# A change to a kernel

A Trainium2 kernel in raw Bass. Each change is traced through the code before it is run; then its result is given, and at the end why.

## The inputs

From the reference program:

~~~python
D_MODEL = 2048
BATCH = 1
SEQ = 256
DEPTH = 1
POOL_WIDTH = D_MODEL // 2
POOL_WINDOWS = (2, 4, 8, 16)
POOL_GROUP = POOL_WIDTH // len(POOL_WINDOWS)
LRU_WIDTH = D_MODEL // 2
LRU_HEADS = 8
LRU_HEAD_DIM = LRU_WIDTH // LRU_HEADS
CONV_WIDTH = 4
LRU_C = 8.0
MIX_WIDTH = POOL_WIDTH + LRU_WIDTH
IN_PROJ_WIDTH = POOL_WIDTH + 2 * LRU_WIDTH
PEER_HEADS = 8
PEER_N_KEYS = 128
PEER_N_EXPERTS = PEER_N_KEYS * PEER_N_KEYS
PEER_D_KEY = 256
PEER_HALF = PEER_D_KEY // 2
PEER_TOPK = 16
PEER_CHUNK = 128
EPS = 1e-6
CHUNK = 64
Q_BLOCK = 128
SB_HEADS = 8
SB_HEAD_DIM = 128
D_SB = SB_HEADS * SB_HEAD_DIM
D_CONV = D_MODEL // 2
CONV_WIDTH_2 = 31
D_FF = 4 * D_MODEL
IN_SPLITS = (D_SB, D_SB, D_SB, D_CONV, D_CONV, D_MODEL, D_MODEL)
D_IN = sum(IN_SPLITS)
_drawn_inputs = setup_inputs
def setup_inputs(seed=0):
    out = dict(first_inputs(seed))
    for name, value in second_inputs(seed + 1).items():
        if name != "x":
            out[name + "_2"] = value
    return out
def setup_inputs(seed=0):
    import zlib
    import numpy as np
    out = dict(_drawn_inputs(seed))
    spreads = {}
    factors = {'pool_b': 3.428,
     'gate_a_b': 22.026,
     'gate_x_b': 21.4,
     'g_pre_mix_2': 3.081,
     'g_conv_ln_2': 46.533,
     'b_conv_ln_2': 44.447,
     'g_post_mix_2': 10.321,
     'g_pre_mlp_2': 32.573,
     'g_post_mlp_2': 62.31,
     'b_in_2': 4.02,
     'b_dw_2': 5.443}
    for name, (base, spread) in spreads.items():
        noise = np.random.default_rng([zlib.crc32(name.encode()), seed]).standard_normal(out[name].shape)
        drawn = base * np.exp(spread * noise) if base else spread * noise
        out[name] = __import__('jax').numpy.asarray(drawn.astype(out[name].dtype))
    for name, factor in factors.items():
        out[name] = (out[name] * factor).astype(out[name].dtype)
    return out
~~~

## The kernel

This version passes the check below. Parts that the changes do not touch are left out, as marked.

~~~python
from contextlib import ExitStack
import concourse.bass as bass
from concourse import mybir
from concourse.alu_op_type import AluOpType as ALU
F32 = mybir.dt.float32
F32R = mybir.dt.float32r
BF16 = mybir.dt.bfloat16
U32 = mybir.dt.uint32
ACT = mybir.ActivationFunctionType
AX = mybir.AxisListType
T = 256
NRAW = 8
NW = 7
# ... lines 14 to 23 left out
CI, CTRI, CONE, CIOTA, CRC, CEND = 0, 128, 256, 384, 512, 576
N = 544
LX, PL, GT, OT, WQ = 0, 8, 16, 24, 40
KEPT = 8
UB = [56 + 16 * c for c in range(KEPT)] + [56 + 32 * c for c in range(KEPT, 8)]
VB = [56 + 16 * KEPT + 16 * c for c in range(KEPT)] + [b + 16 for b in UB[KEPT:]]
F0, SG, MG, YO = 312, 352, 384, 400
# ... lines 31 to 37 stand in the diff
def stage_of(u):
    if u < PL:
        return "lx", u, 0
    if u < GT:
        return "pl", u - PL, 0
    if u < OT:
        return "gt", u - GT, 0
    if u < WQ:
        return "ot", u - OT, 0
    if u < UB[0]:
# ... lines 48 to 63 left out
    c, j = divmod(u - M0, 32)
    return ("up", j, c) if j < 16 else ("dn", j - 16, c)
STAGE = [stage_of(u) for u in range(N)]
HALVES = []
for _u in range(N):
    if _u in GROUPS:
        HALVES += [(_u + _n, _p) for _p in range(2) for _n in range(GROUPS[_u])]
    elif _u not in INSIDE:
        HALVES += [(_u, 0), (_u, 1)]
NH = len(HALVES)
# ... lines 74 to 80 stand in the diff
for _u in range(N):
    _n[_u in SCALE_V] += STAGE[_u][0] in ("lx", "pl", "gt", "wq", "u", "gb", "ga", "qkv", "sg")
    SCALED.append(_n[_u in SCALE_V])
TSQ = []
_n = 0
for _u in range(N):
    TSQ.append(_n)
    _n += {"gt": 1, "ot": 1, "wq": 1, "u": 1, "gb": 1, "ga": 1, "qkv": 1, "sg": 1, "mg": 2, "up": 1}.get(STAGE[_u][0], 0)
    if _u == F0 - 1:
        NORM_TS = _n
        _n += 1
MIX = ((0, 1), (1, 2), (2, 4), (4, 6), (6, 8), (8, 10), (10, 12), (12, 14), (14, 16))
MIX_POOL = (4, 7)
MIX_DVE = [n for n in range(len(MIX)) if n not in MIX_POOL]
# ... lines 95 to 105 stand in the diff
ROUTE_AT = {61: ((0, 0),), 62: ((1, 0), (2, 0), (3, 0)), 63: ((0, 1), (1, 1)), 64: ((2, 1), (3, 1), (0, 2)),
            65: ((1, 2), (2, 2), (3, 2)), 66: ((0, 3),), 67: ((1, 3), (2, 3), (3, 3))}
INPUT_AT = {9: (0, 1, 2), 11: (3,)}
BETA_AT = {13: (0,), 15: (1,), 17: (2,), 18: (3,)}
SCAN_AT = {16: (0,), 17: (1,), 18: (2, 3), 19: (4, 5), 20: (6, 7)}
# ... lines 111 to 116 stand in the diff
    if _u >= WQ + 6 and _u % 2 == 0:
        CAND_AT[(_u - WQ - 6) // 2] = len(TOP_AT) + len(CAND_AT)
    if _u == WQ + 4:
# ... lines 120 to 122 left out
AT0 = [F0 + 10 * a + 11 for a in range(4)]
AT_PE, AT_ACT, AT_DVE, AT_POOL = (1, 7, 10), (2, 3, 9, 11), (2, 4, 8), (5, 8)
PAIRED = list(range(F0 + 1, F0 + 5)) + [a + t + 1 for a in AT0 for t in AT_PE] + [SG + 21, SG + 25]
PHASED += [F0 + 5] + [a + t + 2 for a in AT0 for t in (1, 7)] + [AT0[3] + 12, SG + 22, SG + 26]
# ... lines 127 to 134 left out
def build(nc, ins, out):
    ctx = ExitStack()
    with ctx:
# ... lines 138 to 141 left out
        def sem(name):
            return ctx.enter_context(nc.semaphore(name))
# ... lines 144 to 152 left out
        raw, lo = [wts[i][f"raw{i}"] for i in range(NRAW)], [wts[i][f"lo{i}"] for i in range(NRAW)]
        hi = [sb(f"hi{i}", [128, 8, 128], F32R) for i in range(NW)]
        ZA = sb("ZA", [128, 16, 512], F32R)
        X = sb("X", [128, 16, T])
# ... lines 157 to 196 left out
        acc, tQ = [sb(f"acc{i}", [128, T]) for i in range(2)], [sb(f"tQ{i}", [128, T]) for i in range(2)]
        tcol = sb("tcol", [128, 2])
        tA = [sb(f"tA{i}", [128, T]) for i in range(3)]
        tS = [sb(f"tS{i}", [128, T]) for i in range(4)]
        GB = [ps(f"G{i}") for i in range(4)]
        MB = [ps(f"M{i}") for i in range(4)]
        scr = nc.dram_tensor("g_scratch", [128 * 128 * T, 1], F32, kind="Internal").ap()
        hscr = nc.dram_tensor("h_scratch", [KEPT - 2, 128, 16 * T], F32, kind="Internal").ap()
        ident, tri, ones, iota = (con[:, c:c + 128] for c in (CI, CTRI, CONE, CIOTA))
        iota16 = con[:, CIOTA:CIOTA + 16]
        ZB, Y, S1, O, CV, A1, Gc = zb["ZB"], ry["Y"], zb["S1"], ry["O"], ry["CV"], rr["A1"], rr["Gc"]
# ... lines 208 to 218 left out
        def C(name, i=0):
            return col[:, COL0[name] + i:COL0[name] + i + 1]
        def over(r, n):
            return r[:, :].unsqueeze(1).broadcast_to([128, n, T])
        s_raw = [sem(f"s_raw{i}") for i in range(NRAW)]
        s_x = [sem(f"s_x{i}") for i in range(4)]
        s_g1, s_con, s_gw, s_poolw, s_keys, s_mn = (
            sem(n) for n in ("s_g1", "s_con", "s_gw", "s_poolw", "s_keys", "s_mn"))
        s_gz, s_ixa, s_idx = (sem(n) for n in ("s_gz", "s_ixa", "s_idx"))
        s_sc = [sem("s_sc0"), sem("s_sc1")]
        s_hs = [sem(f"s_hs{i}") for i in range(4)]
        s_hr = [sem("s_hr0"), sem("s_hr1")]
# ... lines 231 to 238 stand in the diff
        s_fo, s_pad, s_gpp, s_sqx, s_fs = (
            sem(n) for n in ("s_fo", "s_pad", "s_gpp", "s_sqx", "s_fs"))
        s_spa, s_spd, s_cv, s_gate, s_sg, s_dec, s_sq, s_b0, s_b1, s_scan, s_gel, s_gm = (
            sem(n) for n in ("s_spa", "s_spd", "s_cv", "s_gate", "s_sg", "s_dec", "s_sq", "s_b0", "s_b1", "s_scan", "s_gel", "s_gm"))
        s_tail, s_pmm, s_pd = sem("s_tail"), sem("s_pmm"), sem("s_pd")
        s_xa = sem("s_xa")
# ... lines 245 to 252 stand in the diff
            sem(n) for n in ("s_ucp", "s_sgl", "s_glu", "s_dw", "s_qkv", "s_vtm", "s_vt", "s_qk", "s_zt", "s_spx", "s_spm1", "s_spk", "s_trm", "s_tri", "s_msk", "s_ex", "s_avm", "s_av"))
        s_sig, s_lns, s_lnu, s_lnc, s_lnq, s_lnt, s_lnx, s_sgm, s_sil = (
            sem(n) for n in ("s_sig", "s_lns", "s_lnu", "s_lnc", "s_lnq", "s_lnt", "s_lnx", "s_sgm", "s_sil"))
        s_mg, s_u, s_yg, s_pmd, s_pmp, s_rsd, s_rsp, s_rsq, s_rss, s_rn = (
            sem(n) for n in ("s_mg", "s_u", "s_yg", "s_pmd", "s_pmp", "s_rsd", "s_rsp", "s_rsq", "s_rss", "s_rn"))
        s_rl, s_dy, s_yd, s_last, s_fm, s_fd, s_fp = (
            sem(n) for n in ("s_rl", "s_dy", "s_yd", "s_last", "s_fm", "s_fd", "s_fp"))
        def weights(u, p):
            st, i, c = STAGE[u]
            ks = range(8 * p, 8 * p + 8)
            if st == "lx":
                return ins["w_in"][8 + i, p], ZA, ks
            if st == "pl":
                return ins["w_in"][2 * POOL_G[i // 2] + i % 2, p], ZA, ks
            if st == "gt":
                return ins["w_in"][16 + i, p], ZA, ks
            if st == "ot":
                return ins["w_out"][i, p], ZB, ks if p else OUT_ORDER
            if st == "wq":
                return ins["wq"][i, p], ZA, ks
# ... lines 273 to 279 stand in the diff
                return ins["w_in2"][24 + i, p], ZA, ks
            if st == "qkv":
                return ins["w_in2"][8 * c + i, p], ZA, ks
            if st == "sg":
                return ins["w_in2"][40 + 16 * c + i, p], ZA, ks
            if st == "mg":
                return ins["w_sc"][i, p], ZB, ks
            if st == "yo":
                return ins["w_o"][i, p], ZA, ks
            if st == "up":
                return ins["w_up"][16 * c + i, p], ZA, ks
            return ins["w_down"][i, 2 * c + p], ZB, ks
        def scaled(u):
            return (s_scv if u in SCALE_V else s_scl), SCALED[u]
        def low_of(b):
            return b + 1 - sum(BANK[w] < b for w in NARROW)
        def mixed(n):
            a, b = MIX[n]
            if n in MIX_POOL:
                return U2[:, a:b, :]
            return MB[(1, 2, 0)[MIX_DVE.index(n) % 3]][:, 0:256 * (b - a)].rearrange("p (k t) -> p k t", k=b - a)
# ... lines 301 to 306 stand in the diff
        def sync_program(sp_):
            for h, (u, p) in enumerate(HALVES):
                if h == 3:
# ... lines 310 to 316 stand in the diff
                else:
                    sp_.wait_ge(s_fd, OUT_D.index(n) + 1)
                sp_.dma_start(out[:, 2 * n:2 * n + 2, :], X[:, 2 * n:2 * n + 2, :]).then_inc(s_out, 16)
            sp_.wait_ge(s_out, 128)
        def tensor_program(pe):
            def operand_ready(u, k):
                st, i, c = STAGE[u]
                if u == LX:
                    pe.wait_ge(s_zx, k + 1)
                elif u == OT and k < 8:
                    pe.wait_ge(s_zp, OUT_ORDER.index(k) + 1)
                elif u == OT:
# ... lines 329 to 338 stand in the diff
                    pe.wait_ge(s_zo, k + 1)
                elif u == MG:
                    pe.wait_ge(s_zc, k - 7)
                elif u == YO:
                    pe.wait_ge(s_zm, k + 1)
                elif u == M0:
                    pe.wait_ge(s_zr, MIX_OF[k] + 1)
                elif u in DNB:
                    pe.wait_ge(s_zf, 16 * c + k + 1)
            def weights_ready(h):
                pe.wait_ge(s_lo, h + 1)
# ... lines 350 to 355 stand in the diff
                if u in NARROW:
                    pe.matmul(G[:, 0:256], w, Z[:, k, 0:256], start=first, stop=False, skip_group_check=True)
                    pe.matmul(G[:, 0:256], w, Z[:, k, 256:512], start=False, stop=False, skip_group_check=True)
                else:
                    pe.matmul(G[:, 0:512], w, Z[:, k, :], start=first, stop=False, skip_group_check=True)
            def rest(u, p, n, k, G, last):
                m = pe.matmul(G[:, 0:256], lo[POS[u][p] % NRAW][:, k % 8, :], weights(u, p)[1][:, k, 0:256], start=False,
                              stop=last, skip_group_check=True)
                if n == 7:
                    m.then_inc(s_mm, 1)
# ... lines 366 to 372 left out
            def half(u, p):
# ... lines 374 to 378 left out
                ks = list(enumerate(weights(u, p)[2]))
                x = 0
                for step in rhythm(u, p):
                    for n, k in ks[x:x + step]:
                        operand_ready(u, k)
                        if n == 0:
                            pe.wait_ge(s_hi, POS[u][p] + 1)
                        high(u, p, k, GB[b % 4], n == 0 and start)
                    if x == 0:
                        weights_ready(POS[u][p])
# ... lines 389 to 400 stand in the diff
                                weights_ready(POS[w][p])
                            product(w, p, n, k, GB[BANK[w] % 4], p == 0 and n == 0, p == 1 and n == 7)
            def total(m, a, b=None, sem_a=None, sem_b=None):
                pe.wait_ge(*sem_a)
                t = pe.matmul(MB[m][:, 0:256], ones, a[:, :], start=True, stop=b is None, skip_group_check=True)
                if b is not None:
                    pe.wait_ge(*sem_b)
                    t = pe.matmul(MB[m][:, 0:256], ones, b[:, :], start=False, stop=True, skip_group_check=True)
                return t
            def gates(j):
                M = MB[(j + 1) % 4]
# ... lines 412 to 417 left out
                pe.matmul(M[:, 256:512], ry["gxw"][:, j, :], XC[:, j, :], start=True, stop=True,
                          skip_group_check=True).then_inc(s_gate, 1)
# ... lines 420 to 430 left out
            def scores(i):
                M, S = MB[(14 + i) % 4], tS[TSQ[WQ + i] % 4]
# ... lines 433 to 443 left out
            def attention(a, step):
                h0 = 2 * a
                if step == 0:
# ... lines 447 to 449 left out
                    for h in (h0, h0 + 1):
                        for b in range(2):
                            at = 256 * (h - h0) + 128 * b
                            t = pe.transpose(MB[0][:, at:at + 128], qkv[:, h % 4, 2, 128 * b:128 * b + 128], ident)
                    t.then_inc(s_vtm, 1)
                    for n in range(2):
# ... lines 456 to 461 left out
                        pe.matmul(M[:, 256:384], k[:, 128:256], q[:, 128:256], start=True, stop=True,
                                  skip_group_check=True).then_inc(s_qk, 1)
                if step == 1:
                    pe.wait_ge(s_spk, a + 1)
                    pe.wait_ge(s_vt, a + 1)
                    for n in range(2):
                        M, S = MB[(3, 0)[n]], sp[a % 2]
                        pe.matmul(M[:, 0:256], tri, S[:, n, 0:256], start=True, stop=False, skip_group_check=True)
                        pe.matmul(M[:, 128:256], ones, S[:, n, 256:384], start=False, stop=True, skip_group_check=True)
                        pe.matmul(M[:, 256:384], tri, S[:, n, 256:384], start=True, stop=True,
                                  skip_group_check=True).then_inc(s_trm, 1)
                if step == 2:
                    pe.wait_ge(s_ex, a + 1)
                    pe.wait_ge(s_zt, 2 * a + 1)
                    M, Z = MB[1], zs[a % 2]
                    for n in range(2):
                        v = VT[:, (h0 + n) % 4, :]
                        pe.matmul(M[:, 256 * n:256 * n + 256], v[:, 0:128], Z[:, n, 0:256], start=True, stop=False,
                                  skip_group_check=True)
# ... lines 481 to 483 left out
            def last_norm():
                pair = [GB[(BANK[N - 1] + n + 1) % 4][:, :] for n in range(len(OUT_E))]
                def add(n, src, first):
                    k = slice(2 * OUT_E[n], 2 * OUT_E[n] + 2)
                    return pe.matmul(pair[n], ident, src[:, k, :].rearrange("p k t -> p (k t)"), start=first, stop=not first,
                                     skip_group_check=True)
# ... lines 490 to 501 left out
                for M in (MB[2], GB[BANK[N - 1] % 4]):
                    pe.matmul(M[:, 0:256], ones, R2[:, :], start=True, stop=True, skip_group_check=True).then_inc(s_last, 1)
                add(2, X, True)
# ... lines 505 to 507 left out
            for u in range(N + 1):
                if u == M0:
                    total(0, acc[0], tQ[1], (s_acc, 59), (s_sqr, 64)).then_inc(s_mean, 1)
                if u == N:
                    last_norm()
# ... lines 513 to 521 stand in the diff
                for j in GATES_AT.get(u, ()):
                    gates(j)
                if u in (11, 13, 15, 17):
                    pool_dense((u - 11) // 2)
                if u == WQ + 1:
                    pe.wait_ge(s_pd, 8)
                    total(1, acc[0], None, (s_acc, 15)).then_inc(s_mean, 1)
# ... lines 529 to 532 left out
                if u == F0 + 2:
                    total(2, acc[0], None, (s_acc, 45)).then_inc(s_mean, 1)
# ... lines 535 to 587 left out
        def scalar_program(act):
# ... lines 589 to 600 left out
            def evac(u, part):
# ... lines 602 to 616 left out
                if st == "ot" and part == 1:
# ... lines 618 to 620 left out
                    act.activation((tQ[(i - 1) % 2] if i else acc[0])[:, :], X[:, i, :], ACT.Square).then_inc(s_sqr, 1)
                if st == "ot" and part == (1 if i == 15 else 3):
                    act.activation(ZA[:, i, 0:256], X[:, i, :], ACT.Copy, scale=C("g2", i)).then_inc(s_zhh, 1)
                if st == "u" and c < 2 and part == 3:
# ... lines 625 to 628 left out
                    act.wait_ge(*scaled(u))
                    act.activation((A1 if c else Y)[:, i, :], b[:, :], ACT.Gelu_apprx_tanh).then_inc(s_ag, 1)
                if st == "u" and 2 <= c < KEPT and part == 2:
                    act.wait_ge(*scaled(u))
                    act.activation(b[:, :], b[:, :], ACT.Gelu_apprx_tanh).then_inc(s_ag, 1)
# ... lines 634 to 661 stand in the diff
                    else:
                        act.wait_ge(s_glu, i - 1)
                    act.wait_ge(*scaled(u))
                    act.activation(acc[i % 2][:, :], b[:, :], ACT.Sigmoid, bias=C("b_in", 32 + i)).then_inc(s_sgl, 1)
                if st == "qkv" and part == 3:
                    if i >= 4:
                        act.wait_ge(s_qk, 2 * ((i - 4) // 2) + 2)
                    act.wait_ge(*scaled(u))
                    act.activation(qkv[:, i % 4, c, :], b[:, :], ACT.Identity, bias=C("b_in", 8 * c + i)).then_inc(s_qkv, 1)
                if st == "sg" and part == 3:
                    if c and i == 10:
                        act.wait_ge(s_dw, 8 * TAPS)
                    act.wait_ge(*scaled(u))
# ... lines 675 to 693 left out
                if u == M0 - 1 and part == 1:
                    G = GB[BANK[u] % 4][:, 0:256]
# ... lines 696 to 713 left out
                if st == "dn" and c == 3 and part == 2:
# ... lines 715 to 719 left out
                    if i == 15:
# ... lines 721 to 724 left out
                        for n, p in enumerate(OUT_E):
                            act.wait_ge(s_last, n + 3)
                            act.activation(X[:, 2 * p:2 * p + 2, :].rearrange("p k t -> p (k t)"),
                                           GB[(BANK[N - 1] + n + 1) % 4][:, :], ACT.Copy).then_inc(s_fo, 1)
                        for n, p in enumerate(OUT_E):
                            act.wait_ge(s_fo, n + 2)
                            act.dma_start(out[:, 2 * p:2 * p + 2, :], X[:, 2 * p:2 * p + 2, :]).then_inc(s_out, 16)
            def post_mix():
                for n, (a, b) in enumerate(MIX):
                    if n in MIX_POOL:
                        act.wait_ge(s_pmp, 2 * MIX_POOL.index(n) + 2)
                    else:
                        act.wait_ge(s_pmd, 2 * MIX_DVE.index(n) + 2)
# ... lines 738 to 749 stand in the diff
                if j == 0:
                    act.wait_ge(s_fs, 6)
                act.activation(rg[:, j, :], M[:, 0:256], ACT.Sigmoid, bias=C("gab", j)).then_inc(s_sg, 1)
                act.activation(ig[:, j, :], M[:, 256:512], ACT.Sigmoid, bias=C("gxb", j)).then_inc(s_sg, 1)
            def pool_split(n):
                for mi in range(2):
                    act.wait_ge(s_pd, 2 * n + mi + 1)
                    act.activation(ZB[:, 2 * POOL_G[n] + mi, 0:256], tQ[mi][:, :], ACT.Copy).then_inc(s_zph, 1)
            def decay(j0):
                for j in range(j0, j0 + 4):
                    act.wait_ge(s_sg, 2 * j + 2)
                    act.wait_ge(s_spd, 4)
                    act.activation(S1[:, j, :], rg[:, j, :], ACT.Tanh, scale=sp4[:, 2, j:j + 1]).then_inc(s_dec, 1)
# ... lines 763 to 767 left out
            def load_g(c):
                size = 16 * 128 * T
                src = scr[size * c:size * c + size, :].rearrange("(j i t) o -> i j (t o)", j=16, i=128)
                act.dma_start(Gc[:, :, :], src).then_inc(s_gc, 16)
# ... lines 772 to 799 left out
            for i in range(4):
                act.dma_start(X[:, xcut[i]:xcut[i + 1], :], ins["xT"][:, xcut[i]:xcut[i + 1], :]).then_inc(s_x[i], 16)
                if i == 0:
                    act.dma_start(col[:, 0:16], ins["cols"][:, 0:16]).then_inc(s_g1, 16)
            act.dma_start(col[:, 16:NCOL], ins["cols"][:, 16:NCOL]).then_inc(s_con, 16)
            act.dma_start(con[:, :], ins["con"][:, 0:CEND]).then_inc(s_con, 16)
            act.wait_ge(s_g1, 16)
            for k in range(16):
                if k in xcut:
                    act.wait_ge(s_x[xcut.index(k)], 16)
                act.activation(ZA[:, k, 0:256], X[:, k, :], ACT.Copy, scale=C("g1", k)).then_inc(s_zxh, 1)
                for h in SPLIT_X.get(k, ()):
                    prep(h)
            def squares(i):
                act.activation(sqx[:, 4 * i:4 * i + 4, :], X[:, 4 * i:4 * i + 4, :], ACT.Square).then_inc(s_sqx, 1)
# ... lines 815 to 827 stand in the diff
                    act.dma_start(neg[:, :], ins["con"][:, CEND + 384:CEND + 768]).then_inc(s_mn, 16)
                if WQ + 3 <= u < WQ + 19:
                    clear_g(u - WQ - 3)
# ... lines 831 to 833 left out
                if u == 2:
                    act.wait_ge(s_con, 32)
                    act.dma_start(ry["gaw"][:, :, :], ins["gaw"]).then_inc(s_gw, 16)
                    act.dma_start(ry["gxw"][:, :, :], ins["gxw"]).then_inc(s_gw, 16)
                if u == 3:
                    act.wait_ge(s_mean, 1)
                    act.activation(R1[:, :], MB[0][:, 0:256], ACT.Sqrt, scale=1.0 / 2048, bias=C("eps")).then_inc(s_root, 1)
# ... lines 841 to 868 left out
                if u in (60, 61, 63, 65):
# ... lines 870 to 874 left out
                    act.activation(fxs[n % 2][:, :, :, :], If[:, t, :, half, :].unsqueeze(3).broadcast_to([128, 8, 16, 16]),
                                   ACT.Copy).then_inc(s_ifx, 1)
# ... lines 877 to 880 left out
                if u == VB[0] - 8:
                    act.wait_ge(s_sc[0], 2048)
# ... lines 883 to 893 stand in the diff
                        load_h(c)
                if u == F0 + 2:
                    act.wait_ge(s_mean, 3)
                    act.activation(R3[:, :], MB[2][:, 0:256], ACT.Sqrt, scale=1.0 / 2048, bias=C("eps")).then_inc(s_root, 1)
                    act.wait_ge(s_nfd, 1)
                    b = tS[NORM_TS % 4]
                    act.activation(b[:, :], b[:, :], ACT.Sqrt, scale=1.0 / 2048, bias=C("eps")).then_inc(s_root, 1)
                for a, step in attention_at(u, AT_ACT):
                    attention(a, step)
                if u in (SG + 12, SG + 13):
                    for j in range(4 * (u - SG - 12), 4 * (u - SG - 12) + 4):
                        act.wait_ge(s_av, 4)
                        act.activation(ZB[:, j, 0:256], O[:, j, :], ACT.Copy).then_inc(s_zoh, 1)
# ... lines 907 to 931 left out
        def vector_program(dve):
# ... lines 933 to 937 left out
            def join(u, dst, n=0):
                b = BANK[u] + n
                dve.wait_ge(s_low, low_of(b))
                dve.tensor_tensor(dst, GB[b % 4][:, 0:256], tA[b % 3][:, :], ALU.add).then_inc(s_join, 1)
            def scale(u, b, R):
# ... lines 943 to 968 left out
            def evac(u, part):
# ... lines 970 to 1002 left out
                if u in SCALE_V and u >= WQ and part == (2 if u in (F0, F0 + 1) else 1):
                    if u == F0:
                        dve.wait_ge(s_rc, 1)
                    scale(u, b[:, :], R2)
                if st == "gt" and part == 3:
                    dve.wait_ge(s_zgh, i + 1)
                    dve.tensor_tensor(ZB[:, 8 + i, 256:512], b[:, :], ZB[:, 8 + i, 0:256].bitcast(F32),
                                      ALU.subtract).then_inc(s_zg, 1)
                if st == "ot" and part == (1 if i == 15 else 3):
# ... lines 1012 to 1028 stand in the diff
                    if i == 0:
                        dve.wait_ge(s_ucp, 5)
                    dve.scalar_tensor_tensor(out=UC[i % 5][:, 30:286], in0=b[:, :], scalar=C("b_in", 24 + i),
                                             in1=acc[i % 2][:, :], op0=ALU.add, op1=ALU.mult).then_inc(s_glu, 1)
                if st == "mg" and part == 1:
                    ring_free(q + 1)
                    join(u, tS[(q + 1) % 4][:, :], 1)
                if st == "mg" and part == 3:
                    dve.wait_ge(s_zmh, i + 1)
                    dve.tensor_tensor(ZA[:, i, 256:512], b[:, :], ZA[:, i, 0:256].bitcast(F32),
                                      ALU.subtract).then_inc(s_zm, 1)
# ... lines 1040 to 1092 left out
            def pool_tail(n, u):
# ... lines 1094 to 1100 left out
                src, w, at = b, 1, TAIL_END[n - 1] if n else 0
# ... lines 1102 to 1115 left out
            def pool_dense(n):
                M = MB[(n + 1) % 4]
# ... lines 1118 to 1127 left out
            def top16(srcs, vals, idxs, width, sem_, at, last):
                R = [mr[t][:, 0:width] for t in range(2)]
# ... lines 1130 to 1143 left out
            def route(i):
                h, s = divmod(i, 2)
                M = MB[(14 + i) % 4]
# ... lines 1147 to 1181 left out
            def match(n):
                t, half = divmod(n, 2)
                at = selb[:, half, t, :].rearrange("p (h k) -> p h k", h=8).unsqueeze(2).broadcast_to([128, 8, 16, 16])
# ... lines 1185 to 1223 left out
            def softmax(t, step):
                s3 = TS[:, t, :].rearrange("p (h k) -> p h k", h=8)
                g3 = sel[:, t, :].rearrange("p (h k) -> p h k", h=8)
                if step == 0:
                    dve.tensor_tensor(g3, s3, s3[:, :, 0:1].broadcast_to([128, 8, 16]), ALU.subtract).then_inc(s_sfs, 1)
                else:
                    dve.wait_ge(s_sfe, t + 1)
                    dve.tensor_reduce(sm[:, t, 0:8], g3, AX.X, ALU.add).then_inc(s_sfn, 1)
                    dve.wait_ge(s_sfn, 3 * t + 1)
                    dve.reciprocal(sm[:, t, 0:8], sm[:, t, 0:8]).then_inc(s_sfn, 1)
# ... lines 1234 to 1242 stand in the diff
            def depthwise(first, count):
                for x in range(first, min(first + count, 8 * TAPS)):
                    j, k = divmod(x, TAPS)
                    b, w = UC[j % 5], C("w_dw", 8 * k + j)
                    if k == 0:
                        dve.wait_ge(s_glu, j + 1)
                        dve.tensor_scalar(CV[:, j, :], b[:, 0:256], w, C("b_dw", j), ALU.mult, ALU.add).then_inc(s_dw, 1)
# ... lines 1250 to 1269 left out
            for k in range(16):
                dve.wait_ge(s_zxh, k + 1)
                dve.scalar_tensor_tensor(out=ZA[:, k, 256:512], in0=X[:, k, :], scalar=C("g1", k),
                                         in1=ZA[:, k, 0:256].bitcast(F32), op0=ALU.mult, op1=ALU.subtract).then_inc(s_zx, 1)
                for h in SPLIT_X.get(k, ()):
                    prep(h)
            def squares_sum(p):
                dve.wait_ge(s_sqx, 2 * p + 2)
                for n, w in enumerate((4, 2, 1)):
                    a, b = sqx[:, 8 * p:8 * p + w, :], sqx[:, 8 * p + w:8 * p + 2 * w, :]
                    if n:
                        dve.wait_ge(s_fs, 3 * p + n)
                    dve.tensor_tensor(a if w > 1 else tQ[p][:, :].unsqueeze(1), a, b, ALU.add).then_inc(s_fs, 1)
            taps = 0
# ... lines 1284 to 1296 stand in the diff
                    dve.wait_ge(s_con, 32)
                    dve.tensor_tensor(gpp[:, :], col[:, COL0["gpost"]:COL0["gpost"] + 16],
                                      col[:, COL0["gpmlp"]:COL0["gpmlp"] + 16], ALU.mult).then_inc(s_gpp, 1)
# ... lines 1300 to 1443 left out
        def pool_program(pool):
            def scale(u, b, R):
                pool.wait_ge(s_join, BANK[u] + 1)
                pool.tensor_tensor(b, b, R[:, :], ALU.mult).then_inc(s_scl, 1)
            def evac(u, part):
# ... lines 1449 to 1451 left out
                if st == "ot" and part == 1:
                    pool.wait_ge(s_join, BANK[u] + 1)
                    pool.tensor_tensor(X[:, i, :], b[:, :], X[:, i, :], ALU.add).then_inc(s_xa, 1)
                    if i:
                        pool.wait_ge(s_sqr, i + 1)
                        if i > 1:
                            pool.wait_ge(s_acc, i - 1)
                        pool.tensor_tensor(acc[0][:, :], acc[0][:, :], tQ[(i - 1) % 2][:, :], ALU.add).then_inc(s_acc, 1)
                if st in ("wq", "u") and u not in SCALE_V and part == 1:
# ... lines 1461 to 1481 stand in the diff
                    pool.tensor_tensor(b[:, :], b[:, :], SGS[:, i, :], ALU.mult).then_inc(s_mg, 1)
                if st == "mg" and part == 2:
                    t = tS[(q + 1) % 4]
                    pool.wait_ge(s_join, BANK[u] + 2)
# ... lines 1486 to 1489 left out
                if st == "yo" and part == 1 and 0 < i < 15:
                    pool.wait_ge(s_sqr, i + 49)
                    if i >= 2:
                        pool.wait_ge(s_acc, i + 44)
                    pool.tensor_tensor(acc[0][:, :], acc[0][:, :], tQ[(i - 1) % 2][:, :], ALU.add).then_inc(s_acc, 1)
# ... lines 1495 to 1513 left out
            def gate_kept(c, n):
# ... lines 1515 to 1521 left out
                pool.tensor_tensor(B[:, k, :], B[:, k, :], Gc[:, k, :], ALU.mult).then_inc(s_gta, 1)
# ... lines 1523 to 1530 left out
                    pool.indirect_dma_start(scr, bass.IndirectOffsetOnAxis(IDX[:, t, k:k + 1], 0), sel[:, t, k:k + 1], None,
                                            compute_op=ALU.add).then_inc(s_sc[t], 16)
            for b in XL:
# ... lines 1534 to 1541 stand in the diff
                        pool.memset(b[:, 0:30], 0.0).then_inc(s_ucp, 1)
                if WQ + 5 <= u < WQ + 21 and u % 2 == 1:
                    h = (u - WQ - 5) // 2
# ... lines 1545 to 1622 left out
def _gemm(w):
    K, N = w.shape
# ... lines 1625 to 1635 left out
    before = (i[:, None] < i[None, :]).astype(f)
# ... lines 1637 to 1684 left out
~~~

## The check

Each version is built for the chip and then run in the instruction-level simulator with its race detector on. The run must end, and the outputs must be finite and agree with the reference within bounds. A version can fail by a data race, a semaphore race, a deadlock, NaN or inf, wrong values, a read of memory that it has not written, or a refusal by the build. The simulator fills memory that was never written with NaN and refuses most reads of bytes that still belong to an earlier tile.

## Change 1, to the kernel above

~~~diff
--- before.py
+++ after.py
@@ -31,7 +31,7 @@
 M0 = 416
 UPB = [M0 + 32 * c for c in range(4)]
 DNB = [M0 + 16 + 32 * c for c in range(4)]
-GROUPS = {LX: 3, VB[0]: 2, M0: 3}
+GROUPS = {LX: 3, F0: 2, M0: 3}
 INSIDE = [g + n for g, c in GROUPS.items() for n in range(1, c)]
 OUT_ORDER = (6, 7, 4, 5, 2, 3, 0, 1)
 POOL_G = (3, 2, 1, 0)
@@ -74,7 +74,7 @@
 POS = [[0, 0] for _ in range(N)]
 for _h, (_u, _p) in enumerate(HALVES):
     POS[_u][_p] = _h
-BANK = [u + max(0, min(u, YO) - MG) for u in range(N + 1)]
+BANK = [u + max(0, min(u, YO) - MG) - max(0, min(u, F0) - VB[0]) for u in range(N + 1)]
 SCALE_V = list(range(OT)) + list(range(UB[0], VB[0])) + list(range(F0, MG))
 SCALED = []
 _n = [0, 0]
@@ -95,11 +95,11 @@
 MIX_OF = [n for n, (a, b) in enumerate(MIX) for _ in range(a, b)]
 def evacuated_at(u):
     held = {0: 4, 1: 4, 2: 4, 3: 5, WQ: WQ + 2, F0: F0 + 3, F0 + 1: F0 + 3, M0: M0 + 3, M0 + 1: M0 + 3, M0 + 2: M0 + 4}
-    return [w for w in range(max(0, u - 3), min(u, N)) if held.get(w, w + 1) == u]
+    return [w for w in range(max(0, u - 3), min(u, N)) if held.get(w, w + 1) == u and STAGE[w][0] != "v"]
 def split_ahead(u):
     return [h for h in ((6,) if u == 0 else (2 * u + 5, 2 * u + 6)) if h < NH]
 NARROW = (M0 - 1, N - 1)
-PHASED = [19, OT + 1, VB[0] + 2] + UB[KEPT:] + [v + 1 for v in VB[1:]] + [MG, YO + 1, M0 + 3, M0 + 5, M0 + 17, M0 + 19] + [
+PHASED = [19, OT + 1, MG, YO + 1, M0 + 3, M0 + 5, M0 + 17, M0 + 19] + [
     u for c in range(1, 4) for u in (UPB[c], DNB[c] + 1)]
 OUT_E, OUT_D, OUT_P = (0, 1, 2), (3, 4, 5), (6, 7)
 OUT_PAIRS = (6, 3, 4, 5, 7)
@@ -111,6 +111,15 @@
 GATES_AT = {5: (0, 1), 6: (2,), 7: (3, 4), 8: (5, 6), 9: (7,)}
 SPLIT_X = {0: (0, 1), 1: (2,), 7: (3, 4, 5)}
 TAIL_END = [7, 13, 18, 22]
+V_LAST = VB[KEPT - 1]
+SUMS_AT = {V_LAST + 4 * q + 5 + n: t for q in range(3) for n, t in enumerate(((4 * q, 4 * q + 1), (4 * q + 2,), (4 * q + 3,)))}
+def gates_split_at(u):
+    if u < VB[0]:
+        return (0, range(4)) if u == VB[0] - 1 else None
+    if u == VB[0]:
+        return 0, range(4, 8)
+    c, n = divmod(u - VB[0] + 3, 16)
+    return (c, (2 * n, 2 * n + 1)) if n < 4 and 0 < c < KEPT else None
 ROUNDS = [(t, h) for h in range(8) for t in range(2)]
 TOP_AT, CAND_AT = {}, {}
 for _u in range(WQ + 4, WQ + 22):
@@ -231,8 +240,8 @@
         s_gc, s_out = sem("s_gc"), sem("s_out")
         s_hi, s_lo, s_mm, s_low, s_join, s_scl, s_scv = (
             sem(n) for n in ("s_hi", "s_lo", "s_mm", "s_low", "s_join", "s_scl", "s_scv"))
-        s_zxh, s_zx, s_zph, s_zp, s_zgh, s_zg, s_zhh, s_zh, s_zah, s_za, s_zuh, s_zu = (
-            sem(n) for n in ("s_zxh", "s_zx", "s_zph", "s_zp", "s_zgh", "s_zg", "s_zhh", "s_zh", "s_zah", "s_za", "s_zuh", "s_zu"))
+        s_zxh, s_zx, s_zph, s_zp, s_zgh, s_zg, s_zhh, s_zh, s_zah, s_za = (
+            sem(n) for n in ("s_zxh", "s_zx", "s_zph", "s_zp", "s_zgh", "s_zg", "s_zhh", "s_zh", "s_zah", "s_za"))
         s_zih, s_zi, s_zoh, s_zo, s_zch, s_zc, s_zmh, s_zm, s_zrh, s_zr, s_zfh, s_zf = (
             sem(n) for n in ("s_zih", "s_zi", "s_zoh", "s_zo", "s_zch", "s_zc", "s_zmh", "s_zm", "s_zrh", "s_zr", "s_zfh", "s_zf"))
         s_mean, s_root, s_rcp, s_sqr, s_acc = (sem(n) for n in ("s_mean", "s_root", "s_rcp", "s_sqr", "s_acc"))
@@ -245,8 +254,8 @@
         s_key, s_top, s_route, s_cand, s_ctop, s_if, s_dga, s_eq, s_ifx, s_pkd, s_sel = (
             sem(n) for n in ("s_key", "s_top", "s_route", "s_cand", "s_ctop", "s_if", "s_dga", "s_eq", "s_ifx", "s_pkd", "s_sel"))
         s_sfs, s_sfe, s_sfn = sem("s_sfs"), sem("s_sfe"), sem("s_sfn")
-        s_ag, s_gta, s_gl2, s_gm2, s_vx = (
-            sem(n) for n in ("s_ag", "s_gta", "s_gl2", "s_gm2", "s_vx"))
+        s_ag, s_gta, s_vea, s_ved, s_vtp, s_vad = (
+            sem(n) for n in ("s_ag", "s_gta", "s_vea", "s_ved", "s_vtp", "s_vad"))
         s_xg, s_nfp, s_nfd, s_rc, s_xs = (
             sem(n) for n in ("s_xg", "s_nfp", "s_nfd", "s_rc", "s_xs"))
         s_ucp, s_sgl, s_glu, s_dw, s_qkv, s_vtm, s_vt, s_qk, s_zt, s_spx, s_spm1, s_spk, s_trm, s_tri, s_msk, s_ex, s_avm, s_av = (
@@ -273,7 +282,9 @@
             if st == "u":
                 return ins["pu"][16 * c + i, p], ZA, ks
             if st == "v":
-                return ins["pv"][i, 2 * c + p], ZB, ks
+                q, n = i // 4, 2 * (i % 4) + p
+                part = ins["pv"][4 * q:4 * q + 4, 2 * c + n // 4, :, 256 * (n % 4):256 * (n % 4) + 256]
+                return part.rearrange("q p f -> p q f"), ZB, range(2 * n, 2 * n + 2)
             if st == "gb":
                 return ins["w_in2"][32 + i, p], ZA, ks
             if st == "ga":
@@ -301,6 +312,11 @@
         def done(u, p=1):
             return POS[u][p] + 1
         xcut = (0, 1, 5, 10, 16)
+        VM = [(MB[0], MB[1]), (GB[0], GB[1]), (GB[2], GB[3]), (MB[2], MB[3])]
+        def by_token(q, h):
+            return A1[:, 4 * q + 2 * h:4 * q + 2 * h + 2, :].rearrange("p k t -> p (k t)")
+        def by_feature(i):
+            return VM[i // 4][i % 4 // 2][:, 256 * (i % 2):256 * (i % 2) + 256]
         def spilled(u):
             n = u - UB[2]
             return s_hs[n % 4], 16 * (n // 4 + 1)
@@ -310,7 +326,10 @@
                     sp_.wait_ge(s_x[2], 16)
                 if h >= NRAW:
                     sp_.wait_ge(s_mm, h - NRAW + 1)
-                sp_.dma_start(raw[h % NRAW][:, :], weights(u, p)[0]).then_inc(s_raw[h % NRAW], 16)
+                r = raw[h % NRAW][:, :]
+                if STAGE[u][0] == "v":
+                    r = r.rearrange("p (q f) -> p q f", q=4)
+                sp_.dma_start(r, weights(u, p)[0]).then_inc(s_raw[h % NRAW], 16)
             for n in OUT_PAIRS:
                 if n in OUT_P:
                     sp_.wait_ge(s_fp, 2 * OUT_P.index(n) + 2)
@@ -329,10 +348,6 @@
                     pe.wait_ge(s_zg, k - 7)
                 elif u == WQ:
                     pe.wait_ge(s_zh, k + 1)
-                elif u in VB[:KEPT] and k % 2 == 0:
-                    pe.wait_ge(s_za, 8 * c + k // 2 + 1)
-                elif u in VB[KEPT:]:
-                    pe.wait_ge(s_zu, 16 * (c - KEPT) + k + 1)
                 elif u == F0:
                     pe.wait_ge(s_zi, k + 1)
                 elif u == MG and k < 8:
@@ -350,6 +365,8 @@
             def bank_free(b):
                 if b >= 4:
                     pe.wait_ge(s_join, b - 3)
+                if BANK[F0] <= b < BANK[F0] + 4:
+                    pe.wait_ge(s_vad, 4 if b % 4 < 2 else 6)
             def high(u, p, k, G, first):
                 w = hi[POS[u][p] % NW][:, k % 8, :]
                 Z = weights(u, p)[1]
@@ -389,12 +406,41 @@
                     for n, k in ks[x:x + step]:
                         rest(u, p, n, k, GB[b % 4], n == 7 and stop)
                     x += step
+            def expert_half(u, p):
+                i, c = STAGE[u][1:]
+                q, n = i // 4, 2 * (i % 4) + p
+                if c == 0 and n == 0:
+                    pe.wait_ge(s_join, BANK[VB[0]])
+                if q == 0:
+                    pe.wait_ge(s_za, 8 * c + n + 1)
+                weights_ready(POS[u][p])
+                whi = hi[POS[u][p] % NW][:, :, :].rearrange("p (q k) f -> p q k f", k=2)
+                wlo = lo[POS[u][p] % NRAW][:, :, :].rearrange("p (q k) f -> p q k f", k=2)
+                for x in range(2):
+                    for h, G in enumerate(VM[q]):
+                        zhi, zlo = (ZB[:, 2 * n + x, at:at + 128] for at in (128 * h, 256 + 128 * h))
+                        pe.matmul(G[:, :], zhi, whi[:, :, x, :], start=c == 0 and n == 0 and x == 0, stop=False, skip_group_check=True)
+                        pe.matmul(G[:, :], zhi, wlo[:, :, x, :], start=False, stop=False, skip_group_check=True)
+                        m = pe.matmul(G[:, :], zlo, whi[:, :, x, :], start=False, stop=c == 7 and n == 7 and x == 1,
+                                      skip_group_check=True)
+                m.then_inc(s_mm, 1)
+            def expert_turn(q):
+                pe.wait_ge(s_vea, q + 1)
+                pe.wait_ge(s_ved, q + 1)
+                for i in range(4 * q, 4 * q + 4):
+                    for h in range(2):
+                        at = 128 * (i % 4)
+                        t = pe.transpose(by_feature(i)[:, 128 * h:128 * h + 128], by_token(q, h)[:, at:at + 128], ident)
+                    if i % 2:
+                        t.then_inc(s_vtp, 1)
             def group(u):
                 units = range(u, u + GROUPS[u])
                 for w in units:
                     bank_free(BANK[w])
                 for p in range(2):
                     for n, k in enumerate(range(8 * p, 8 * p + 8)):
+                        if u == F0 and k == 4:
+                            expert_turn(3)
                         operand_ready(u, k)
                         for w in units:
                             if n == 0:
@@ -513,9 +559,14 @@
                     break
                 if u in GROUPS:
                     group(u)
+                elif STAGE[u][0] == "v":
+                    expert_half(u, 0)
+                    expert_half(u, 1)
                 elif u not in INSIDE:
                     half(u, 0)
                     half(u, 1)
+                if u in range(V_LAST + 4, F0, 4):
+                    expert_turn((u - V_LAST) // 4 - 1)
                 if u == 3:
                     pe.wait_ge(s_con, 32)
                     total(0, tQ[0], tQ[1], (s_fs, 3), (s_fs, 6)).then_inc(s_mean, 1)
@@ -634,28 +685,6 @@
                 if st == "u" and 2 <= c < KEPT and part == 3:
                     act.wait_ge(s_ag, 16 * c + i + 1)
                     act.dma_start(hscr[c - 2][:, T * i:T * i + T], b[:, :]).then_inc(spilled(u)[0], 16)
-                if st == "u" and c >= KEPT and part == 2:
-                    act.wait_ge(*scaled(u))
-                    act.activation(b[:, :], b[:, :], ACT.Gelu_apprx_tanh).then_inc(s_gl2, 1)
-                if st == "u" and c >= KEPT and part == 3:
-                    act.wait_ge(s_gm2, 16 * (c - KEPT) + i + 1)
-                    act.wait_ge(s_mm, done(VB[c - 1] + 15, i // 8))
-                    act.activation(ZB[:, i, 0:256], b[:, :], ACT.Copy).then_inc(s_zuh, 1)
-                if st == "v" and c == 7 and part == 2:
-                    act.wait_ge(s_join, BANK[u] + 1)
-                    if i >= 2:
-                        act.wait_ge(s_acc, 2 * i + 12)
-                    act.activation((tQ[0] if i else acc[0])[:, :], X[:, i, :], ACT.Square).then_inc(s_sqr, 1)
-                    act.activation(X[:, i, :], X[:, i, :], ACT.Copy, scale=C("gf", i)).then_inc(s_xg, 1)
-                    if i == 15:
-                        act.wait_ge(s_xg, i + 1)
-                        act.activation(ZA[:, i, 0:256], X[:, i, :], ACT.Copy, scale=C("gpm", i)).then_inc(s_zih, 1)
-                    if i >= 2:
-                        act.wait_ge(s_acc, 2 * i + 13)
-                    act.wait_ge(s_xg, i + 1)
-                    act.activation((tQ[1] if i else acc[1])[:, :], X[:, i, :], ACT.Square).then_inc(s_sqr, 1)
-                if st == "v" and c == 7 and i < 15 and part == 3:
-                    act.activation(ZA[:, i, 0:256], X[:, i, :], ACT.Copy, scale=C("gpm", i)).then_inc(s_zih, 1)
                 if st == "gb" and part == 3:
                     if i < 2:
                         act.wait_ge(s_mean, 4)
@@ -738,12 +767,27 @@
                     act.activation(ZA[:, a:b, 0:256], mixed(n), ACT.Copy).then_inc(s_zrh, 1)
                     if n == 6:
                         prep(2 * M0 + 6)
-            def gate_split(c, part):
-                for n in range(4 * part, 4 * part + 4):
+            def gate_split(c, pairs):
+                for n in pairs:
                     if c:
-                        act.wait_ge(s_mm, done(VB[c] - 1, part))
+                        act.wait_ge(s_mm, done(VB[c] - 4 + n // 2, n % 2))
                     act.wait_ge(s_gta, 4 * c + n // 2 + 1)
                     act.activation(ZB[:, 2 * n:2 * n + 2, 0:256], HB[c % 2][:, 2 * n:2 * n + 2, :], ACT.Copy).then_inc(s_zah, 1)
+            def expert_out(q):
+                act.wait_ge(s_mm, done(V_LAST + 4 * q + 3))
+                act.wait_ge(s_za, 64)
+                act.activation(by_token(q, 0), VM[q][0][:, :], ACT.Copy).then_inc(s_vea, 1)
+            def expert_sum(i):
+                act.wait_ge(s_vad, i // 2 + 1)
+                if i >= 2:
+                    act.wait_ge(s_acc, 2 * i + 12)
+                act.activation((tQ[0] if i else acc[0])[:, :], X[:, i, :], ACT.Square).then_inc(s_sqr, 1)
+                act.activation(X[:, i, :], X[:, i, :], ACT.Copy, scale=C("gf", i)).then_inc(s_xg, 1)
+                act.wait_ge(s_xg, i + 1)
+                act.activation(ZA[:, i, 0:256], X[:, i, :], ACT.Copy, scale=C("gpm", i)).then_inc(s_zih, 1)
+                if i >= 2:
+                    act.wait_ge(s_acc, 2 * i + 13)
+                act.activation((tQ[1] if i else acc[1])[:, :], X[:, i, :], ACT.Square).then_inc(s_sqr, 1)
             def gates(j):
                 M = MB[(j + 1) % 4]
                 act.wait_ge(s_gate, j + 1)
@@ -815,13 +859,15 @@
             squares(0)
             squares(1)
             for u in range(N + 1):
-                if u in VB[1:KEPT]:
-                    gate_split(VB.index(u), 0)
-                if u in VB[:KEPT]:
-                    gate_split(VB.index(u), 1)
+                if u == F0:
+                    expert_out(3)
                 walk(u, evac, prep)
-                if u == VB[0] - 1:
-                    gate_split(0, 0)
+                if gates_split_at(u):
+                    gate_split(*gates_split_at(u))
+                if u in range(V_LAST + 4, F0, 4):
+                    expert_out((u - V_LAST) // 4 - 1)
+                for i in SUMS_AT.get(u, range(12, 16) if u == F0 else ()):
+                    expert_sum(i)
                 if u == F0:
                     act.wait_ge(s_mm, done(F0 - 1))
                     act.dma_start(mask[:, :], ins["con"][:, CEND:CEND + 384]).then_inc(s_mn, 16)
@@ -883,11 +929,8 @@
                     act.wait_ge(s_sc[1], 2048)
                     load_g(0)
                 for c in range(7):
-                    if c < KEPT and u == VB[c]:
+                    if u == VB[c]:
                         act.wait_ge(s_gta, 4 * c + 4)
-                        load_g(c + 1)
-                    if c >= KEPT and u == VB[c] + 1:
-                        act.wait_ge(s_gm2, 16 * (c - KEPT + 1))
                         load_g(c + 1)
                 for c in range(2, KEPT):
                     if u == VB[c - 2] + 1:
@@ -1012,17 +1055,6 @@
                     dve.wait_ge(s_zhh, i + 1)
                     dve.scalar_tensor_tensor(out=ZA[:, i, 256:512], in0=X[:, i, :], scalar=C("g2", i),
                                              in1=ZA[:, i, 0:256].bitcast(F32), op0=ALU.mult, op1=ALU.subtract).then_inc(s_zh, 1)
-                if st == "u" and c >= KEPT and part == 3:
-                    dve.wait_ge(s_zuh, 16 * (c - KEPT) + i + 1)
-                    dve.tensor_tensor(ZB[:, i, 256:512], b[:, :], ZB[:, i, 0:256].bitcast(F32),
-                                      ALU.subtract).then_inc(s_zu, 1)
-                if st == "v" and part == 1:
-                    dve.wait_ge(s_vx, 16 * c + i + 1)
-                    join(u, X[:, i, :])
-                if st == "v" and c == 7 and part == (1 if i == 15 else 3):
-                    dve.wait_ge(s_zih, i + 1)
-                    dve.scalar_tensor_tensor(out=ZA[:, i, 256:512], in0=X[:, i, :], scalar=C("gpm", i),
-                                             in1=ZA[:, i, 0:256].bitcast(F32), op0=ALU.mult, op1=ALU.subtract).then_inc(s_zi, 1)
                 if st == "ga" and part == 2:
                     dve.wait_ge(*scaled(u))
                     dve.wait_ge(s_sgl, i + 1)
@@ -1234,9 +1266,20 @@
                     dve.wait_ge(s_sfn, 3 * t + 2)
                     dve.tensor_tensor(g3, g3, sm[:, t, 0:8].unsqueeze(2).broadcast_to([128, 8, 16]),
                                       ALU.mult).then_inc(s_sfn, 1)
-            def gate_split(c, part):
+            def expert_out(q):
+                dve.wait_ge(s_mm, done(V_LAST + 4 * q + 3))
+                dve.tensor_copy(by_token(q, 1), VM[q][1][:, :]).then_inc(s_ved, 1)
+            def expert_add(n):
+                x = X[:, 2 * n:2 * n + 2, :].rearrange("p k t -> p (k t)")
+                dve.wait_ge(s_vtp, n + 1)
+                dve.tensor_tensor(x, x, VM[n // 2][n % 2][:, :], ALU.add).then_inc(s_vad, 1)
+            def expert_low(i):
+                dve.wait_ge(s_zih, i + 1)
+                dve.scalar_tensor_tensor(out=ZA[:, i, 256:512], in0=X[:, i, :], scalar=C("gpm", i),
+                                         in1=ZA[:, i, 0:256].bitcast(F32), op0=ALU.mult, op1=ALU.subtract).then_inc(s_zi, 1)
+            def gate_split(c, pairs):
                 B = HB[c % 2]
-                for n in range(4 * part, 4 * part + 4):
+                for n in pairs:
                     dve.wait_ge(s_zah, 8 * c + n + 1)
                     dve.tensor_tensor(ZB[:, 2 * n:2 * n + 2, 256:512], B[:, 2 * n:2 * n + 2, :],
                                       ZB[:, 2 * n:2 * n + 2, 0:256].bitcast(F32), ALU.subtract).then_inc(s_za, 1)
@@ -1284,13 +1327,19 @@
             for u in range(N + 1):
                 if u == SG + 19:
                     depthwise(taps, 1000)
-                if u in VB[1:KEPT]:
-                    gate_split(VB.index(u), 0)
-                if u in VB[:KEPT]:
-                    gate_split(VB.index(u), 1)
+                if u == F0:
+                    expert_out(3)
                 walk(u, evac, prep)
-                if u == VB[0] - 1:
-                    gate_split(0, 0)
+                if gates_split_at(u):
+                    gate_split(*gates_split_at(u))
+                if u in range(V_LAST + 4, F0, 4):
+                    expert_out((u - V_LAST) // 4 - 1)
+                if u == F0 or u in range(V_LAST + 5, F0, 4):
+                    q = 3 if u == F0 else (u - V_LAST - 5) // 4
+                    expert_add(2 * q)
+                    expert_add(2 * q + 1)
+                for i in SUMS_AT.get(u, range(12, 16) if u == F0 else ()):
+                    expert_low(i)
                 if u in (0, 1):
                     squares_sum(u)
                 if u == 2:
@@ -1461,21 +1510,6 @@
                     if u == WQ:
                         pool.wait_ge(s_rcp, 2)
                     scale(u, b[:, :], R2)
-                if st == "u" and c >= KEPT and part == 2:
-                    pool.wait_ge(s_gl2, 16 * (c - KEPT) + i + 1)
-                    if i == 0:
-                        pool.wait_ge(s_gc, 16 * c + 16)
-                    pool.tensor_tensor(b[:, :], b[:, :], Gc[:, i, :], ALU.mult).then_inc(s_gm2, 1)
-                if st == "v" and part == 1:
-                    t = tA[BANK[u] % 3]
-                    pool.wait_ge(s_low, low_of(BANK[u]))
-                    pool.tensor_tensor(t[:, :], t[:, :], X[:, i, :], ALU.add).then_inc(s_vx, 1)
-                if st == "v" and c == 7 and part == 2 and i:
-                    for n in range(2):
-                        pool.wait_ge(s_sqr, 2 * i + n + 17)
-                        if i >= 2:
-                            pool.wait_ge(s_acc, 2 * i - 3 + n + 15)
-                        pool.tensor_tensor(acc[n][:, :], acc[n][:, :], tQ[n][:, :], ALU.add).then_inc(s_acc, 1)
                 if st == "mg" and part == 1:
                     pool.wait_ge(s_join, BANK[u] + 1)
                     pool.wait_ge(s_sig, 2 * i + 1)
@@ -1534,8 +1568,17 @@
                 pool.memset(b[:, 0:3], 0.0).then_inc(s_pad, 1)
             for b in UP:
                 pool.memset(b[:, :, 0:16], 0.0).then_inc(s_pad, 1)
+            def expert_squares(i):
+                for n in range(2):
+                    pool.wait_ge(s_sqr, 2 * i + n + 17)
+                    if i >= 2:
+                        pool.wait_ge(s_acc, 2 * i - 3 + n + 15)
+                    pool.tensor_tensor(acc[n][:, :], acc[n][:, :], tQ[n][:, :], ALU.add).then_inc(s_acc, 1)
             for u in range(N + 1):
                 walk(u, evac, lambda h: None)
+                for i in SUMS_AT.get(u, range(12, 16) if u == F0 else ()):
+                    if i:
+                        expert_squares(i)
                 if u == F0:
                     pool.wait_ge(s_gta, 4 * KEPT)
                     for b in UC:
~~~

### Trace

1. Hunks in order.
- GROUPS moves the pair from VB[0] to F0.
- BANK is held constant over the v units; `evacuated_at` drops v; PHASED loses the v entries.
- V_LAST, SUMS_AT and `gates_split_at` are added.
- Semaphores s_zu, s_zuh, s_gl2, s_gm2, s_vx go; s_vea, s_ved, s_vtp, s_vad come.
- `weights` for v is re-sliced. VM, `by_token` (in A1) and `by_feature` are added, and the raw DMA is split into 4 runs.
- PE: v operand waits go; `bank_free` gains s_vad; `expert_half` and `expert_turn` are added, the latter also inside group F0 at k == 4.
- ACT: v evacuation becomes `expert_out` and `expert_sum`; `gate_split` works by pairs.
- DVE: `expert_out`, `expert_add`, `expert_low`. Pool: `expert_squares`.

2. Constants. KEPT = 8, UB = 56..168, VB = 184..296, F0 = 312, V_LAST = 296. BANK[183] = 183, BANK[184..311] = 184, BANK[312] = 184, BANK[313] = 185. The shift of 128 keeps b % 4 and changes b % 3, but each printed tA index goes through BANK. s_join stands at 184 after unit 183, and `low_of(184)` = 185 follows 184 earlier low copies with no v copies between. The counts stay continuous.

3. Does the weight slice match the old layout? Old: `pv[i, 2c+p]`, [128, 1024], k%8 blocks of 128. New for i = 13, p = 1: q = 3, n = 3, k = 6, 7; half n//4 = 0, columns 768..1023, which are k%8 = 6, 7. For n = 7: half 1, columns 768.., k = 14, 15. The tile holds (q' x f), and "p (q k) f" with k=2 reads block 2q'+x. whi[:, :, x, :] is 4 x 128 = 512 columns, features 4q..4q+3. Contraction is over experts, stationary is 128 tokens, output [tokens, 512 features], one 2 KiB bank. The 3-D moving operand against a 2-D output has equal element counts; nothing printed rejects it. The values match: zhi*whi + zhi*wlo + zlo*whi.

4. Accumulation flags. start is true only at c = 0, n = 0, x = 0, once per bank, eight distinct banks. The Trainium skill's PSUM page says first_mm clears the bits of the whole bank, and here each group owns its whole bank, so interleaving the four q groups over c is harmless. Stop falls at c = 7, n = 7, x = 1. This closes.

5. Are the banks free at the first v matmul? GB: `pe.wait_ge(s_join, BANK[VB[0]])` is 184, all joins through unit 183. MB: at q = 0 PE waits s_za >= 1, which follows s_gta, which follows `load_g(0)`, issued after s_sc reached 2048 on both. The routing reads of MB feed those scatters. PE performs no other printed MB work in v before `expert_turn(0)`.

6. ZB overwrite. For chunk c, units run q outer, n inner. ZB[2n, 2n+1] of the old chunk is last read at i = 12 + n//2, p = n%2, unit VB[c]-4+n//2. ACT waits exactly `done(VB[c] - 4 + n // 2, n % 2)` for the old chunk. `gates_split_at(VB[1]-3 = 197)`: divmod(16,16) = (1,0), pairs 0, 1. At 200: (1,3), pairs 6, 7. At 183: (0, 0..3); at 184: (0, 4..7); at 296: (7, 6..7); 297 gives n = 4, none. s_za totals 64. PE wait 8c+n+1 matches the order.

7. Can the earlier splits deadlock? At u = 197 ACT needs s_gta 5, from gate_kept(1,0), which needs `load_g(1)` issued at u = 184 and h chunk 1, kept in A1. For c = 2, load_h comes at u = 185, after the c = 0 splits. Pool has no v evacuation any more to hold it back. Its gate placement is in left-out lines; the printed dependencies contain no cycle.

8. Weight readiness. `expert_half` waits s_lo only, not s_hi. The body of `prep` is left out; group products likewise use `weights_ready` for hi and lo together. s_mm rises once per half on its last matmul, and the Trainium skill's TensorE page states that MATMULs complete in program order, so that increment covers both h banks.

9. A1 reuse. Last gate read of A1 is c = 7. ACT waits s_za 64 before `by_token(q, 0)`. DVE writes `by_token(q, 1)`, disjoint, after its own splits, each of which waited s_zah, so ACT's reads are finished. At u = 300 q = 0: A1[0:2] by ACT, A1[2:4] by DVE. At F0 q = 3: A1[12:14] and A1[14:16]. Both wait s_mm for unit V_LAST+4q+3: 299, 303, 307, 311.

10. `expert_turn(q)` waits both copies, then overwrites VM[q]. Feature i goes to bank i%4//2, half i%2, tokens h at 128h. The s_vtp increment at odd i gives 2 per q, so `expert_add(n)` waiting n+1 reads the pair i = 2n, 2n+1 in VM[n//2][n%2]. PE then writes only another bank. No bank is shared by two engines at once.

11. F0 banks. 184 and 185 are GB0, GB1, i.e. VM[1], adds n = 2, 3, s_vad >= 4. 186 and 187 are VM[2], s_vad >= 6. The new `bank_free` asks for exactly these. MB[2] in `total(2, ...)` waits s_acc 45, which includes i = 15, whose sums follow s_vad 8. Closed.

12. Deadlock around F0? Group F0 halves 624..627 are prepared by walk(309) to walk(311), needing s_mm up to 621. PE does k = 0..3 with s_zi 1..4 from units 301..303, then waits s_vea 4 and s_ved 4. ACT and DVE run `expert_out(3)` first at F0, then walk prepares 629, 630, needing s_mm 624 at most, which is unit 311. Then DVE waits s_vtp 7, 8, supplied at k = 4, and k = 12..15 receive s_zi 13..16. The chain runs forward. At 300: walk needs s_mm 600, unit 299; at 301 it needs 602, unit 300, already finished before turn(0).

13. Sum counters. SUMS_AT: 301 (0,1), 302 (2), 303 (3), ... 311 (11), then 12..15 at F0. s_sqr starts from 16: i gives 17+2i and 18+2i, matching `2*i+n+17`. s_acc after item i-1's acc[0] is 2i+12, and after acc[1] is 2i+13, matching the tQ reuse waits. i = 15 ends at 45. X: `expert_add` increments s_vad before ACT reads pair i//2; scaling waits s_xg before ZA; DVE reads after s_zih. These are ordered.

14. Could the mask and neg DMAs or the UC memset land on A1 while it is still read? ACT issues the mask after `expert_sum(15)`, which waits s_vad 8; Pool's memset follows `expert_squares(15)`, which waits s_sqr 48. All transposes have then read A1, whatever the aliasing.

15. Weighing. Between engines no printed access is unordered, and no count is off. The riskiest new access is the F0 group writing GB0/GB1 after the turned sums; `pe.wait_ge(s_vad, 4 if b % 4 < 2 else 6)` closes it. Residual risk lies in left-out lines and in the 3-D moving operand. The forecast is a pass.

Verdict before the run: it passes the check (chance of passing: 82 in 100).

### Result

The version passed the check. It also gave the right result on a Trainium2 chip.

## Why change 1 passed

A near version failed with a data race:

~~~text
PsumBankConflict: PSUM bank conflict (core 0): DVE READ(M0) and the earlier PE WRITE(M0) both use PSUM bank 4, partitions 0-31, and nothing orders them: the earlier instruction is PE instruction #8767 and engine DVE is only synchronized with PE instructions through #8765.
Prior Instruction I-25999 :  PE Matmult out=[dt.float32@M0_set+384:[[512, 128], [1, 128]]] in=[dt.float32@con_set:[[576, 128], [1, 128]], dt.float32@A1_set+640:[[4096, 128], [1, 128]]] start_tensor_calc=True stop_tensor_calc=True is_transpose=True tile_size=(128, 128) tile_position=(0, 0)  update:S[s_vtp]++1
[cut]
~~~

From that version to this one:

~~~diff
--- before.py
+++ after.py
@@ -367,5 +367,5 @@
                     pe.wait_ge(s_join, b - 3)
                 if BANK[F0] <= b < BANK[F0] + 4:
-                    pe.wait_ge(s_vad, 8 if b % 4 < 2 else 12)
+                    pe.wait_ge(s_vad, 4 if b % 4 < 2 else 6)
             def high(u, p, k, G, first):
                 w = hi[POS[u][p] % NW][:, k % 8, :]
@@ -432,5 +432,6 @@
                         at = 128 * (i % 4)
                         t = pe.transpose(by_feature(i)[:, 128 * h:128 * h + 128], by_token(q, h)[:, at:at + 128], ident)
-                    t.then_inc(s_vtp, 1)
+                    if i % 2:
+                        t.then_inc(s_vtp, 1)
             def group(u):
                 units = range(u, u + GROUPS[u])
@@ -778,5 +779,5 @@
                 act.activation(by_token(q, 0), VM[q][0][:, :], ACT.Copy).then_inc(s_vea, 1)
             def expert_sum(i):
-                act.wait_ge(s_vad, i + 1)
+                act.wait_ge(s_vad, i // 2 + 1)
                 if i >= 2:
                     act.wait_ge(s_acc, 2 * i + 12)
@@ -1269,7 +1270,8 @@
                 dve.wait_ge(s_mm, done(V_LAST + 4 * q + 3))
                 dve.tensor_copy(by_token(q, 1), VM[q][1][:, :]).then_inc(s_ved, 1)
-            def expert_add(i):
-                dve.wait_ge(s_vtp, i + 1)
-                dve.tensor_tensor(X[:, i, :], X[:, i, :], by_feature(i), ALU.add).then_inc(s_vad, 1)
+            def expert_add(n):
+                x = X[:, 2 * n:2 * n + 2, :].rearrange("p k t -> p (k t)")
+                dve.wait_ge(s_vtp, n + 1)
+                dve.tensor_tensor(x, x, VM[n // 2][n % 2][:, :], ALU.add).then_inc(s_vad, 1)
             def expert_low(i):
                 dve.wait_ge(s_zih, i + 1)
@@ -1333,6 +1335,8 @@
                 if u in range(V_LAST + 4, F0, 4):
                     expert_out((u - V_LAST) // 4 - 1)
-                for i in SUMS_AT.get(u, range(12, 16) if u == F0 else ()):
-                    expert_add(i)
+                if u == F0 or u in range(V_LAST + 5, F0, 4):
+                    q = 3 if u == F0 else (u - V_LAST - 5) // 4
+                    expert_add(2 * q)
+                    expert_add(2 * q + 1)
                 for i in SUMS_AT.get(u, range(12, 16) if u == F0 else ()):
                     expert_low(i)
~~~

The easiest break is in `expert_turn`. `by_feature(i)` puts two features in one 2 KiB bank, so PE writing the second while DVE reads the first touches one bank, though the columns differ.

This version prevents it with `if i % 2:` before `t.then_inc(s_vtp, 1)`. `expert_add(n)` waits `s_vtp` at n + 1, so both features of the bank are written before DVE reads the whole of `VM[n // 2][n % 2]`. PE's next transposes go to the other bank.

The near version incremented after every feature and added one feature at a time. Its message names the PE write at `M0_set+384` from `A1_set+640`. That is q = 0, feature 1, h = 1: 256 + 128 = 384, and 2 * 256 + 128 = 640. PE is #8767, and DVE is synchronized only through #8765. The DVE read is likely `expert_add(0)`, waiting for feature 0 alone.

The rule is by bank and quadrant, not by address. The message applies it, and the Trainium skill's PSUM page states it: a TensorE write against a VectorE read in one bank and quadrant raises `PSUM_COLLISION` at disjoint columns too. The near version on a chip: not run.

The trace in hindsight. The forecast was right, and step 10 decided it: two `s_vtp` increments per q, each after both features of a bank, with PE then writing the other bank. Step 11 closes the reuse of the GB banks with `s_vad` at 4 and 6. 

Steps 5, 7 and 9 leaned on left-out lines: the waits inside `gate_kept`, where the gates are issued, and what `HB` names. Steps 8 and 12 leaned on the left-out bodies of `prep` and `walk`. The simulator pass and the right result on the chip settle the open doubt of step 3, that the strided 3-D moving operand is accepted and gives the right values.

To carry over. When PE results packed several to a PSUM bank are handed to VectorE, check that the semaphore the reader waits on rises only after PE's last write of that batch to the whole bank, not after the columns being read.
